# A change to a kernel

A Trainium2 kernel in raw Bass. Each change is traced through the code before it is run; then its result is given, and at the end why.

## The inputs

From the reference program:

~~~python
D_MODEL = 1024
BATCH = 1
SEQ = 256
DEPTH = 1
GRID_W = 64
CTX_LEN = 256
D_MIX = D_MODEL
HEAD_DIM = 64
RW_W = D_MIX // 4
RW_H = RW_W // HEAD_DIM
RW_DH = HEAD_DIM
RW_LW = 64
RW_LA = 64
RW_LG = 128
NA_W = D_MIX // 2
NA_H = NA_W // HEAD_DIM
NA_KR = 8
NA_KC = 16
SC_W = D_MIX - RW_W - NA_W
SC_K = 3
PEER_H = 8
PEER_NKEYS = 128
PEER_N = PEER_NKEYS * PEER_NKEYS
PEER_DQ = 256
PEER_TOPK = 16
PEER_CHUNK = 128
NORM_EPS = 1e-6
GN_EPS = 64e-5
NEG_INF = -1e30
IN_SPLITS = (RW_W, RW_W, RW_W, 2 * RW_LW, 2 * RW_LA, RW_LG, NA_W, NA_W, NA_W, SC_W, SC_W, SC_W)
D_IN = sum(IN_SPLITS)
DEPTH_2 = 4
N_MIXERS = 3
Q_BLK = 128
EPS = 1e-6
NEG = -1e30
FORCE = 1e4
NSA_HEADS = 16
NSA_DK = 64
NSA_KV = 4
NSA_REP = NSA_HEADS // NSA_KV
CMP_LEN = 32
CMP_STRIDE = 16
CMP_HID = 256
SEL_LEN = 64
SEL_TOPK = 16
WIN = 512
NSA_QW = NSA_HEADS * NSA_DK
NSA_KVW = NSA_KV * NSA_DK
NSA_IN = NSA_QW + 6 * NSA_KVW + 3 * NSA_HEADS
SB_HEADS = 16
SB_DH = D_MODEL // SB_HEADS
DIFF_HEADS = 8
D_FF = 2816
def setup_inputs(seed=0):
    out = dict(first_inputs(seed))
    for name, value in second_inputs(seed + 1).items():
        if name != "x":
            out[name + "_2"] = value
    return out
def setup_inputs(seed=0):
    import zlib
    import numpy as np
    out = dict(_drawn_inputs(seed))
    spreads = {}
    factors = {'norm1_g': 5.956,
     'norm2_g': 62.832,
     'rw_w_up': 61.401,
     'rw_a0': 64.0,
     'rw_k_k': 200.0,
     'rw_k_a': 64.0,
     'rw_lnx_g': 200.0,
     'na_rpb': 64.0,
     'diff_subln_g_2': 46.849,
     'rw_w0': 7.281,
     'rw_a_up': 3.614}
    for name, (base, spread) in spreads.items():
        noise = np.random.default_rng([zlib.crc32(name.encode()), seed]).standard_normal(out[name].shape)
        drawn = base * np.exp(spread * noise) if base else spread * noise
        out[name] = jnp.asarray(drawn.astype(out[name].dtype))
    for name, factor in factors.items():
        out[name] = (out[name] * factor).astype(out[name].dtype)
    return out
~~~

## The kernel

This version passes the check below. Parts that the changes do not touch are left out, as marked.

~~~python
from contextlib import ExitStack, contextmanager
import numpy as np
import concourse.bass as bass
from concourse import mybir
F32 = mybir.dt.float32
F32R = mybir.dt.float32r
U32 = mybir.dt.uint32
ALU = mybir.AluOpType
ACT = mybir.ActivationFunctionType
AX = mybir.AxisListType
P = 128
D = 1024
KD = D // P
T = 256
TT = T // P
# ... lines 16 to 22 left out
BANK = 512
# ... lines 24 to 35 left out
REST_COLS, LAYER_COLS = 4 * KD, 9 * KD
# ... lines 37 to 50 left out
        self.sem = sem
        self.base = 0
    def at(self, n):
        return self.base + n
# ... lines 55 to 58 left out
        self.sem = sem
# ... lines 60 to 78 left out
class Core:
# ... lines 80 to 90 left out
        self.w_used = ctx.enter_context(nc.semaphore("w_used"))
        self.a_loaded = [ctx.enter_context(nc.semaphore(f"a_loaded{s}")) for s in range(A_SLOTS)]
        self.a_used = ctx.enter_context(nc.semaphore("a_used"))
        self.hi_made = ctx.enter_context(nc.semaphore("w_hi_made"))
        self.lo_made = ctx.enter_context(nc.semaphore("w_lo_made"))
        self.w_issued = self.w_taken = 0
        self.split_from = self.split_issued = 0
        self.a_issued = self.a_taken = 0
    def semaphore_of(self, name):
        if name not in self.signals:
            self.signals[name] = self.retired.pop() if self.retired else Signal(
                self.ctx.enter_context(self.nc.semaphore(name)))
        return self.signals[name]
    def retire(self, **counts):
        for name, n in counts.items():
            signal = self.signals.pop(name)
            signal.passed(n)
            self.retired.append(signal)
# ... lines 109 to 114 stand in the diff
        pe.wait_ge(self.w_loaded[n % W_SLOTS], (turn + (n // W_SLOTS + 1)) * 16)
    def issue_w(self, sp, take):
        total = self.w_stream.shape[0]
        upto = min(self.w_taken + take + W_SLOTS, total)
        n = self.w_issued
        if n < W_SLOTS:
            for n in range(0, W_SLOTS):
                sp.dma_start(self.ring[:, n, :], self.w_stream[n]).then_inc(self.w_loaded[n], 16)
            n = W_SLOTS
        turns = (upto - n) // W_SLOTS
        if turns > 1:
            with sp.Fori(0, turns, 1) as i:
                for s in range(W_SLOTS):
                    sp.wait_ge(self.w_used, i * W_SLOTS + (n + s - W_SLOTS + 1))
                    src = self.w_stream[bass.ds(i * W_SLOTS + (n + s), 1), :, :]
                    sp.dma_start(self.ring[:, (n + s) % W_SLOTS, :],
                                 src.rearrange("a p n -> p (a n)")).then_inc(
                                     self.w_loaded[(n + s) % W_SLOTS], 16)
# ... lines 133 to 175 left out
    def ring_dots(self, dve, n, cond_row, cols, each):
        for b in each:
# ... lines 178 to 180 left out
            last = dve.tensor_tensor_reduce(rows, rows, cond_row, 1.0, 0.0, ALU.mult, ALU.add, cols[:, b:b + 1])
            if b == 1:
                last.then_inc(self.w_used, 1)
    def load_w(self, sp, n, turn=0):
        sp.wait_ge(self.w_used, turn * W_SLOTS + (n - W_SLOTS + 1))
        src = self.w_stream[bass.ds(turn * W_SLOTS + n, 1), :, :]
        sp.dma_start(self.ring[:, n % W_SLOTS, :], src.rearrange("a p n -> p (a n)")).then_inc(
            self.w_loaded[n % W_SLOTS], 16)
    def load_a(self, sp, n, turn=0):
        sp.wait_ge(self.a_used, turn * A_SLOTS + (n - A_SLOTS + 1))
        src = self.a_stream[bass.ds(turn * A_SLOTS + (n - A_BASE), 1), :, :]
        sp.dma_start(self.a_ring[:, n % A_SLOTS, :], src.rearrange("a p n -> p (a n)")).then_inc(
            self.a_loaded[n % A_SLOTS], 16)
    def mod_dots(self, dve, n, cond_row, cols):
        dve.wait_ge(self.a_loaded[n % A_SLOTS], (n // A_SLOTS + 1) * 16)
        for b in range(2):
            rows = self.a_ring[:, n % A_SLOTS, b * D:(b + 1) * D]
            last = dve.tensor_tensor_reduce(rows, rows, cond_row, 1.0, 0.0, ALU.mult, ALU.add, cols[:, b:b + 1])
# ... lines 199 to 201 left out
        return eng.activation(out, in_, ACT.Copy, scale=scale)
# ... lines 203 to 207 left out
def wide(ap, n):
    return bass.AP(ap.tensor, ap.offset, [list(x) for x in ap.ap] + [[0, n]])
def shape_columns(core, dve, layer, cols, subs):
    for s in subs:
        dve.tensor_copy(core.shift[:, s, :], cols[:, s, 0, :])
        last = dve.scalar_tensor_tensor(out=core.gain[:, s, :], in0=cols[:, s, 1, :], scalar=1.0,
# ... lines 214 to 218 left out
class Tail:
    def __init__(self, core, ctx, post, pre, order, room=None):
        self.core, self.post, self.pre, self.order = core, post, pre, order
# ... lines 222 to 237 left out
    def post_square(self, act, t, half, n):
        core = self.core
        act.wait_ge(self.y_ready.sem, self.y_ready.at(2 * t + half + 1))
        square = self.ss[:, 0, t, half:half + 1]
        act.activation(self.junk[:, half * BANK:(half + 1) * BANK], core.y[:, 2 * t + half, :], ACT.Square,
# ... lines 243 to 251 left out
        core = self.core
# ... lines 253 to 260 left out
        core = self.core
# ... lines 262 to 272 left out
    def scalar(self, act):
        core = self.core
        act.preload_act_table_set("sqrt_and_others")
        seen = [0] * TT
        for i, (t, half) in enumerate(self.order if self.n_post else ()):
            act.wait_ge(self.y_ready.sem, self.y_ready.at(i + 1))
            square = self.ss[:, 0, t, half:half + 1]
            act.activation(self.junk[:, half * BANK:(half + 1) * BANK], core.y[:, 2 * t + half, :], ACT.Square,
# ... lines 281 to 295 left out
        core = self.core
# ... lines 297 to 304 left out
        core = self.core
# ... lines 306 to 309 left out
    def vector(self, dve):
        core = self.core
# ... lines 312 to 314 left out
        for i, (t, half) in enumerate(self.order if self.n_post else ()):
            part = slice(half * BANK, (half + 1) * BANK)
# ... lines 317 to 329 left out
    def scale_rows(self, dve, t, n):
        core = self.core
# ... lines 332 to 335 left out
        for half in range(2):
            part = slice(half * BANK, (half + 1) * BANK)
            dve.tensor_scalar(self.xn[:, t, part], core.x[:, t, part], self.rate[:, 1, t:t + 1], None,
                              ALU.mult).then_inc(self.xn_made.sem, 1)
    def gated(self, dve, t, half, n):
        core = self.core
        part = slice(half * BANK, (half + 1) * BANK)
# ... lines 343 to 347 left out
        core = self.core
# ... lines 349 to 363 left out
        core, done = self.core, self.core.dve_steps.done
# ... lines 365 to 370 left out
    def warm(self, pe, n):
        core = self.core
        row = core.ones_r[:, 0:1]
        for _ in range(n):
            pe.matmul(core.y[:, 0, :], core.ones_r[:], bass.AP(row.tensor, row.offset, [list(row.ap[0]), [0, BANK]]),
                      start=True, stop=True)
    def tensor(self, pe, warm=WARM):
        core = self.core
# ... lines 379 to 438 left out
    core.split_issued = splits.stop
    tail.passed()
FF_TURNS = (FF_STEPS - 3) // 2
MOD_SHARES = ((28, KD), (20, 2 * KD))
def ffn_stage(core, mod_part, post, pre):
# ... lines 444 to 448 left out
    layer, part = mod_part or (0, 0)
    n_mod = MOD_ITEMS // 2 if mod_part is not None else 0
    n_cols, n_gates = MOD_SHARES[part]
    cols = slice(MOD_SHARES[0][0] * part, MOD_SHARES[0][0] * part + n_cols)
    gate_chunks = slice(KD * part, KD * part + n_gates)
# ... lines 454 to 465 left out
    with ExitStack() as ctx:
# ... lines 467 to 481 left out
        def _(sp):
# ... lines 483 to 491 left out
            for m in range(core.w_issued, w_to):
# ... lines 493 to 497 left out
                elif off == 0 and 0 <= pair < (n_mod - A_SLOTS) // 2:
# ... lines 499 to 515 left out
        def _(pe):
# ... lines 517 to 528 left out
            def down_half(s, t, half):
                halves = [w.rearrange("p (m k) n -> p m (k n)", m=2) for w in core.w_halves(down_item(s))]
                for m in range(2):
                    last = in_three(pe, core.y[:, 2 * t + half, :],
                                    [h[:, s % 2, m, t * P:(t + 1) * P] for h in hid],
                                    [w[:, m, half * BANK:(half + 1) * BANK] for w in halves],
# ... lines 535 to 607 left out
        def _(dve):
# ... lines 609 to 618 left out
            def mods(s):
                if s == 0:
                    dve.wait_ge(cond_made.sem, cond_made.at(1))
                for c in (4 * s, 4 * s + 2):
                    dst = core.mod_cols[:, cols][:, c:c + 2] if c < n_cols else gate_cols[:, c - n_cols:c - n_cols + 2]
                    core.mod_dots(dve, a0 + c // 2, cond_row[:], dst)
            def finish_mods():
# ... lines 626 to 630 left out
                done(dve, dve.tensor_tensor(core.mod_cols[:, cols], core.mod_cols[:, cols], bias[:, 0:n_cols], ALU.add))
# ... lines 632 to 657 left out
    core.split_issued = splits.stop
def projections(core, items, units, side=None, split=True, ahead=S_AHEAD, tables=(), led=0, consts=(), beside=None):
# ... lines 660 to 733 left out
    core.split_issued = splits.stop if split else core.split_issued
# ... lines 735 to 737 left out
def across(core, src, item, out, scale=1.0):
    def half(m):
        return (P, lambda w, h, k: w[:, k, m * P:(m + 1) * P], lambda w, h, k: h[:, k, :])
    return (item, [half(0), half(1)], src,
            lambda eng, is_act, bank: put(eng, is_act, out, bank.rearrange("p (m n) -> p m n", m=2), scale))
def along(core, src, item, out, cols=WN):
    def half(t):
        return (P, lambda w, h, k: h[:, k, t * P:(t + 1) * P], lambda w, h, k: w[:, k, :])
    return (item, [half(0), half(1)], src,
            lambda eng, is_act, bank: put(eng, is_act, out,
                                          bank.rearrange("p (t n) -> p t n", t=TT)[:, :, 0:cols]))
def across_twice(core, src, item, out):
    item, halves, _, _ = across(core, src, item, None)
    def copies(eng, is_act, bank):
        pairs = bank.rearrange("p (m n) -> p m n", m=2)
# ... lines 753 to 762 left out
def out_projection(core, src, ahead=S_AHEAD, post=None, pre=None, room=None):
# ... lines 764 to 821 left out
    core.split_issued = splits.stop
LOGITS = 2 * BANK
L_BUFS = 3
HALVES = (slice(0, DH), slice(DH, 2 * DH))
SCORES_AHEAD = 2
def attention(core, ctx, mixer, split=True):
# ... lines 828 to 835 left out
    n_pairs, ways = mixer.pairs, mixer.value_ways
    with ExitStack() as inner:
        L = core.sb(inner, "logits", [P, L_BUFS, mixer.width])
        pT = core.sb(inner, "probs_T", [P, 2, mixer.turned_width])
# ... lines 840 to 846 left out
        def _(pe):
            def score(p):
                if p >= mixer.score_bufs:
                    pe.wait_ge(logits.sem, logits.at(p - mixer.score_bufs + 1))
                for last in mixer.score(pe, p):
                    last.then_inc(scored.sem, 1)
            def turn(p):
                if mixer.weighs:
                    pe.wait_ge(weighed.sem, weighed.at(p + 1))
                else:
                    pe.wait_ge(raised.sem, raised.at(p + 1))
                if p >= mixer.turn_bufs:
                    pe.wait_ge(copied.sem, copied.at(p - mixer.turn_bufs + 1))
                if mixer.turns_in_out and p >= 2:
                    pe.wait_ge(out.sem, out.at(p - 1))
                mixer.turn(pe, p, L[:, p % L_BUFS, :]).then_inc(turned.sem, 1)
            def value(p):
                pe.wait_ge(copied.sem, copied.at(p + 1))
                if p >= 2:
                    pe.wait_ge(out.sem, out.at(p - 1))
                for last in mixer.value(pe, p, pT[:, p % 2, :]):
# ... lines 868 to 880 stand in the diff
                core.split_lo(pool, n)
            mixer.beside(pool)
        @block.scalar
        def _(act):
            for n in splits:
                core.split_hi(act, n)
            if not mixer.primes:
                act.preload_act_table_set("exp_and_others")
            mixer.prepare_act(act)
            def prime(p):
                act.wait_ge(scored.sem, scored.at(2 * (p + 1)))
                if p >= 2:
                    act.wait_ge(logits.sem, logits.at(p - 1))
                mixer.prime(act, p).then_inc(primed.sem, 1)
            def exps(p):
                act.wait_ge(logits.sem, logits.at(p + 1))
                b = p % L_BUFS
                mixer.exps(act, p, L[:, b, :], mx[:, b, :], sums[:, b, :]).then_inc(raised.sem, 1)
            def copy(p):
# ... lines 900 to 902 left out
                mixer.copies(act, p, pT[:, p % 2, :]).then_inc(copied.sem, 1)
            def copy_out(p):
                act.wait_ge(valued.sem, valued.at(ways * (p + 1)))
                mixer.out(act, p).then_inc(out.sem, 1)
            if mixer.primes:
                act.preload_act_table_set("natural_log_exp_and_others")
                prime(0)
            for p in range(n_pairs + 2):
                if mixer.primes and p + 1 < n_pairs:
                    prime(p + 1)
                if p < n_pairs:
                    exps(p)
                if 1 <= p <= n_pairs:
# ... lines 916 to 919 left out
        def _(dve):
            def logit(p):
# ... lines 922 to 924 left out
                if mixer.primes:
                    dve.wait_ge(primed.sem, primed.at(p + 1))
                b = p % L_BUFS
                mixer.logits(dve, p, L[:, b, :], mx[:, b, :]).then_inc(logits.sem, 1)
            def weigh(p):
                dve.wait_ge(raised.sem, raised.at(p + 1))
                b = p % L_BUFS
                mixer.weigh(dve, p, L[:, b, :], sums[:, b, :]).then_inc(weighed.sem, 1)
            mixer.prepare(dve, L)
            if mixer.tables and not mixer.masked_scores:
                dve.wait_ge(tables.sem, tables.at(16 * mixer.tables))
            logit(0)
            for p in range(n_pairs):
                if p + 1 < n_pairs:
                    logit(p + 1)
                if mixer.weighs:
                    weigh(p)
    core.split_issued = splits.stop if split else core.split_issued
    scored.passed(2 * n_pairs)
    valued.passed(ways * n_pairs)
    for s in (logits, raised, turned, copied, out):
        s.passed(n_pairs)
    if mixer.weighs:
        weighed.passed(n_pairs)
    if mixer.primes:
        primed.passed(n_pairs)
    tables.passed(16 * mixer.tables)
def causal(t):
    return (t + 1) * P
def alibi(core, h, t):
    return core.alibi[:, h, T - causal(t):T]
class Pairs:
# ... lines 957 to 962 stand in the diff
    turn_bufs = 2
    value_ways = 2
    def at(self, p):
        pair, t = p // TT, p % TT
        return pair, t, slice(t * P, (t + 1) * P), causal(t)
    def bank(self, p, half):
        return self.core.ps[:, 2 * (p % self.score_bufs) + half, :]
    def out_bank(self, p):
        return self.core.ps[:, 6 + p % 2, 0:P]
    def prepare(self, dve, L):
        pass
    def prepare_act(self, act):
        pass
    def beside(self, pool):
        pass
    def finish_maxima(self, dve, mx, last):
        self.core.dve_steps.done(dve, last)
        return dve.tensor_scalar(mx, mx, -1.0, None, ALU.mult)
# ... lines 981 to 986 stand in the diff
    cmp_at = 4 * T
    width = 4 * T + DH
    turned_width = 2 * BANK + P
    def __init__(self, core, ctx):
        self.core = core
        self.qT = core.sb(ctx, "qT", [P, KD, T])
        self.ksT = core.sb(ctx, "ksT", [P, NSA_KV, T])
        self.kwT = core.sb(ctx, "kwT", [P, NSA_KV, T])
        self.vs = core.sb(ctx, "vs", [P, TT, NSA_KV * DH])
        self.vw = core.sb(ctx, "vw", [P, TT, NSA_KV * DH])
        self.gate = core.sb(ctx, "gate", [P, TT, 3 * NSA_HEADS])
        self.kcmpT = core.sb(ctx, "kcmpT", [P, NSA_KV, N_CMP])
        self.vcmp = core.sb(ctx, "vcmp", [DH, NSA_KV, 2 * DH])
        self.oT = core.sb(ctx, "oT", [P, KD, T])
    def prepare(self, dve, L):
        self.core.dve_steps.done(dve, dve.memset(L[:, :, self.cmp_at:], 0.0))
        tables = self.core.semaphore_of("attention_tables")
        dve.wait_ge(tables.sem, tables.at(32))
    def cmp(self, L, half):
        return L[:, self.cmp_at + half * CMP_ROWS:self.cmp_at + half * CMP_ROWS + N_CMP]
    def score(self, pe, p):
        pair, t, tok, n = self.at(p)
        g = pair // 2
        for i, keys in enumerate((self.ksT, self.kwT)):
            for half, part in enumerate(HALVES):
                pe.matmul(self.bank(p, half)[:, i * T:i * T + n], self.qT[part, pair, tok], keys[part, g, 0:n],
# ... lines 1013 to 1015 left out
    def logits(self, dve, p, L, mx):
        core = self.core
        pair, t, _, n = self.at(p)
        for half in range(2):
            h = 2 * pair + half
            for i in range(2):
                c = (2 * half + i) * T
                dve.tensor_tensor_reduce(L[:, c:c + n], self.bank(p, half)[:, i * T:i * T + n], alibi(core, h, t),
# ... lines 1024 to 1028 left out
        _, _, _, n = self.at(p)
# ... lines 1030 to 1036 left out
    def weigh(self, dve, p, L, sums):
        core = self.core
        pair, t, _, n = self.at(p)
# ... lines 1040 to 1042 left out
        rates = bass.AP(sums.tensor, sums.offset, [list(sums.ap[0]), [3, 2], [1, 2], [0, n]])
# ... lines 1044 to 1050 left out
        core = self.core
        _, t, _, _ = self.at(p)
# ... lines 1053 to 1060 left out
    def copies(self, act, p, pT):
        core = self.core
        _, t, _, _ = self.at(p)
        m = 2 * (t + 1) * P
        act.activation(pT[:, 0:2 * BANK].rearrange("p (a n) -> p a n", a=2)[:, :, 0:m], core.ps[:, 4:6, 0:m], ACT.Copy)
        rows = CMP_ROWS + N_CMP
        return act.activation(pT[0:rows, 2 * BANK:], core.ps[0:rows, 6 + p % 2, P:2 * P], ACT.Copy)
    def value(self, pe, p, pT):
        pair, t, _, _ = self.at(p)
        g = pair // 2
        O = self.out_bank(p)
        rows = CMP_ROWS + N_CMP
        pe.matmul(O, self.vcmp[0:rows, g, :], pT[0:rows, 2 * BANK:], start=True, stop=False)
        lasts = [None, None]
        for i, v in enumerate((self.vs, self.vw)):
            for j in range(t + 1):
                for half, part in enumerate(HALVES):
                    at = half * BANK + (i * (t + 1) + j) * P
                    lasts[half] = pe.matmul(O[part], v[:, j, g * DH:(g + 1) * DH], pT[:, at:at + P], start=False,
                                            stop=(i == 1 and j == t))
        return lasts
    def out(self, act, p):
        pair, _, tok, _ = self.at(p)
        return act.activation(self.oT[:, pair, tok], self.out_bank(p), ACT.Copy)
# ... lines 1085 to 1090 stand in the diff
    def __init__(self, core, ctx, lam_init):
        self.core = core
        self.lam_init = lam_init
        self.keep = 1.0 - lam_init
        self.lam_in = core.sb(ctx, "lam_in", [P, 4, DH])
        self.lam_s = core.sb(ctx, "lam_s", [P, 2])
        self.lam_junk = core.sb(ctx, "lam_junk", [P, 2, DH])
        self.qT = core.sb(ctx, "qT", [P, DIFF_HEADS, T])
        self.kT = core.sb(ctx, "kT", [P, DIFF_HEADS, T])
        self.v = core.sb(ctx, "v", [P, TT, D])
        self.lam = core.sb(ctx, "lam", [P, 1])
        self.ss = core.sb(ctx, "diff_ss", [P, TT, DIFF_HEADS])
        self.sq = core.sb(ctx, "sq", [P, TT, D])
        self.o = core.sb(ctx, "o", [P, TT, D])
        self.lam_sums, self.lam_exps = core.semaphore_of("diff_sums"), core.semaphore_of("diff_exps")
    def at(self, p):
        t, h = divmod(p, DIFF_HEADS)
        return h, t, slice(t * P, (t + 1) * P), causal(t)
# ... lines 1109 to 1124 left out
    def score(self, pe, p):
        h, _, tok, n = self.at(p)
        return [pe.matmul(self.bank(p, half)[:, 0:n], self.qT[part, h, tok], self.kT[part, h, 0:n],
                          start=True, stop=True) for half, part in enumerate(HALVES)]
    def logits(self, dve, p, L, mx):
        core = self.core
        h, t, _, n = self.at(p)
        for half in range(2):
            last = dve.tensor_tensor_reduce(L[:, half * T:half * T + n], self.bank(p, half)[:, 0:n],
# ... lines 1134 to 1137 left out
        _, _, _, n = self.at(p)
# ... lines 1139 to 1143 left out
        core = self.core
        _, _, _, n = self.at(p)
# ... lines 1146 to 1153 left out
        core = self.core
        _, t, _, _ = self.at(p)
        for j in range(t + 1):
            last = pe.transpose(core.ps[:, 4 + p % 2, j * P:(j + 1) * P], L[:, j * P:(j + 1) * P], core.ident[:])
        return last
    def copies(self, act, p, pT):
        _, _, _, n = self.at(p)
        return act.activation(pT[:, 0:n], self.core.ps[:, 4 + p % 2, 0:n], ACT.Copy)
    def value(self, pe, p, pT):
        h, t, _, _ = self.at(p)
        for j in range(t + 1):
            last = pe.matmul(self.out_bank(p), pT[:, j * P:(j + 1) * P], self.v[:, j, h * P:(h + 1) * P],
                             start=(j == 0), stop=(j == t))
        return [last]
    def out(self, act, p):
        h, t, _, _ = self.at(p)
        act.activation(self.sq[:, t, h * P:(h + 1) * P], self.out_bank(p), ACT.Square, accum_out=self.ss[:, t, h:h + 1])
        return act.activation(self.o[:, t, h * P:(h + 1) * P], self.out_bank(p), ACT.Copy)
class Stick(Pairs):
# ... lines 1173 to 1178 stand in the diff
    turned_width = 2 * T
    def __init__(self, core, ctx):
        self.core = core
        self.qT = core.sb(ctx, "qT", [P, KD, T])
        self.kT = core.sb(ctx, "kT", [P, KD, T])
        self.v = core.sb(ctx, "v", [P, TT, D])
        self.oT = core.sb(ctx, "oT", [P, KD, T])
        self.soft = core.sb(ctx, "soft", [P, 2, 2, T])
        self.scan = core.sb(ctx, "scan", [P, 2, T])
        self.after = core.sb(ctx, "after", [P, P])
    def scores_of(self, p, n):
        b = 2 * (p % 2)
        return self.core.ps[:, b:b + 2, 0:n]
    def score(self, pe, p):
        pair, _, tok, n = self.at(p)
        if p == 0:
            loaded = self.core.semaphore_of("tables_in")
            pe.wait_ge(loaded.sem, loaded.at(16 * self.tables))
        for half, part in enumerate(HALVES):
            pe.matmul(self.bank(p, half)[:, 0:n], self.qT[part, pair, tok], self.kT[part, pair, 0:n],
                      start=True, stop=False)
        return [pe.matmul(self.bank(p, half)[:, tok], self.core.ident[:], self.after[:], start=False, stop=True)
                for half in range(2)]
    def prime(self, act, p):
        _, _, _, n = self.at(p)
# ... lines 1204 to 1209 left out
        core = self.core
        _, _, _, n = self.at(p)
        soft, scan = self.soft[:, p % 2, :, 0:n], self.scan[:, :, 0:n]
        L = L.rearrange("p (a n) -> p a n", a=2)
        S = self.scores_of(p, n)
# ... lines 1215 to 1222 left out
        _, _, _, n = self.at(p)
        both = L.rearrange("p (a n) -> p a n", a=2)[:, :, 0:n]
        return act.activation(both, both, ACT.Exp)
    def turn(self, pe, p, L):
        core = self.core
        _, t, _, _ = self.at(p)
# ... lines 1229 to 1235 left out
        _, _, _, n = self.at(p)
        return act.activation(pT[:, 0:2 * n], self.core.ps[:, 4 + p % 2, 0:2 * n], ACT.Copy)
    def value(self, pe, p, pT):
        pair, t, _, _ = self.at(p)
# ... lines 1240 to 1249 left out
        pair, _, tok, _ = self.at(p)
# ... lines 1251 to 1257 left out
        core.alibi = core.sb(ctx, "alibi", [P, NSA_HEADS, T])
# ... lines 1259 to 1290 left out
def build_blocks(dve, blk, srcT, pe_col, i, taps):
    for c in taps:
        for up in range(2):
            part = slice(up * DH, (up + 1) * DH)
# ... lines 1295 to 1299 left out
def compress(core, n, blk, w2, srcT, pe_col):
# ... lines 1301 to 1303 left out
    built = core.semaphore_of("cmp_blocks_built")
# ... lines 1305 to 1307 left out
    with ExitStack() as ctx:
# ... lines 1309 to 1314 left out
        def _(dve):
            build_blocks(dve, blk, srcT, pe_col, 1, range(CMP_LEN // 2)).then_inc(built.sem, 1)
# ... lines 1317 to 1319 left out
            for i in range(2):
# ... lines 1321 to 1323 left out
                else:
                    for half, part in enumerate(HALVES):
                        rows = slice(half * CMP_ROWS, half * CMP_ROWS + N_CMP)
                        dve.tensor_copy(n.vcmp[rows, :, part],
                                        core.ps[0:N_CMP, 5, 0:NSA_KV * DH].rearrange("p (g n) -> p g n", g=NSA_KV))
        @block.scalar
        def _(act):
            gate = n.gate[:]
            core.act_steps.done(act, act.activation(gate, gate, ACT.Sigmoid))
            for i in range(2):
                act.wait_ge(hid.sem, hid.at(i + 1))
                for m in range(2):
                    last = act.activation(hT[:, i, m, :], core.ps[:, 2 * i + m, 0:nb], ACT.Gelu_apprx_tanh)
                last.then_inc(act_h.sem, 1)
                if i == 0:
                    for item in splits:
                        core.split_hi(act, item)
        @block.tensor
        def _(pe):
# ... lines 1343 to 1351 stand in the diff
                            last = pe.matmul(core.ps[:, 2 * i + m, 0:nb], w[:, k, m * P:(m + 1) * P],
                                             blk[:, i, part * KD + k, :],
                                             start=(part == 0 and k == 0), stop=(part == 1 and k == KD - 1))
                    last.then_inc(core.w_used, 1)
                pe.wait_ge(core.w_used, item + 1)
                pe.sem_inc(hid.sem, 1)
            for i in range(2):
                pe.wait_ge(act_h.sem, act_h.at(i + 1))
                if i == 0:
                    pe.wait_ge(consts.sem, consts.at(32))
                    for half in range(2):
                        for m in range(2):
                            last = pe.matmul(core.ps[half * DH:(half + 1) * DH, 4, 0:nb], w2[:, 0, m, :],
                                             hT[:, 0, m, :], start=(m == 0), stop=(m == 1))
                else:
                    for g in range(NSA_KV):
                        for m in range(2):
                            last = pe.matmul(core.ps[0:N_CMP, 5, g * DH:(g + 1) * DH],
# ... lines 1370 to 1375 stand in the diff
    for s in (hid, act_h, outs):
        s.passed(2)
def stick_stage(core):
    with ExitStack() as ctx:
        n = Stick(core, ctx)
        units = [across(core, core.h_split, i, n.qT[:, 2 * i:2 * i + 2, :], DH ** -0.5) for i in range(4)]
        units += [across(core, core.h_split, 4 + i, n.kT[:, 2 * i:2 * i + 2, :]) for i in range(4)]
        units += [along(core, core.h_split, 8 + i, n.v[:, :, i * WN:(i + 1) * WN]) for i in range(4)]
        projections(core, 12, units, tables=[(n.after[:], "after")], led=LEAD)
        attention(core, ctx, n)
        out_projection(core, n.oT, 1, 1, 2, [flat(n.qT), flat(n.kT), flat(n.v)])
def diff_stage(core, layer):
    nc = core.nc
    lam_init = 0.8 - 0.6 * float(np.exp(-0.3 * layer))
    consts = core.semaphore_of("diff_consts")
    ss, roots = core.semaphore_of("diff_squares"), core.semaphore_of("diff_roots")
    normed, turned = core.semaphore_of("diff_normed"), core.semaphore_of("diff_turned")
    gained = core.semaphore_of("diff_gained")
    with ExitStack() as ctx:
        n = Diff(core, ctx, lam_init)
        core.alibi = core.sb(ctx, "alibi", [P, NSA_HEADS, T])
# ... lines 1397 to 1401 left out
        projections(core, 12, units, tables=[(core.alibi[:], "alibi")], led=LEAD,
                    consts=[(n.lam_in[:].rearrange("p n d -> p (n d)"), lam_dram.partition_broadcast(P), consts),
                            (g[:], core.io["subln_g"], consts)])
# ... lines 1405 to 1443 left out
def second_block(core):
    taken = {"nsa": 0}
    with ExitStack() as ctx:
        core.start_splits(ctx)
        core.mod_cols = core.sb(ctx, "mod_cols", [P, 6 * KD])
        core.ones_r = core.sb(ctx, "ones_r", [P, P], F32R)
        core.cmp_bias = core.sb(ctx, "cmp_bias", [P, NSA_HEADS, TT, N_CMP])
        core.cmp_valid = core.sb(ctx, "cmp_valid", [P, TT, N_CMP])
        tables = core.semaphore_of("attention_tables")
        with core.nc.Block() as block:
# ... lines 1454 to 1458 left out
            def _(dve):
                ones = core.ones[:, 0:1]
                dve.tensor_copy(core.ones_r[:], bass.AP(ones.tensor, ones.offset, [list(ones.ap[0]), [0, P]]))
        pre_stage(core, 0)
        for layer, kind in enumerate(MIXERS):
# ... lines 1464 to 1468 left out
            elif kind == "stick":
# ... lines 1470 to 1502 left out
    after = np.where(np.arange(P)[None, :] < q, np.float32(0.0), np.float32(NEG))
    return {"alibi": alibi, "cmp_bias": cmp_bias, "cmp_valid": cmp_valid, "after": after,
            "ident": np.eye(P, dtype=np.float32)}
def second_layout(a):
    w = []
    nsa = 0
    for layer, kind in enumerate(MIXERS):
        w += ffn_items(a["ffn_w1_2"][layer, 0], a["ffn_w2_2"][layer, 0])
        if kind == "nsa":
            cols = a["nsa_w_in_2"][nsa]
            main = NSA_HEADS * DH + 6 * NSA_KV * DH
            q, kc, vc, ks, vs, kw, vw = np.split(cols[:, :main], [1024 + 256 * i for i in range(6)], 1)
            gates = cols[:, main:].reshape(D, NSA_HEADS, 3)[:, :, [1, 2, 0]].reshape(D, 3 * NSA_HEADS)
# ... lines 1516 to 1525 left out
    cols = np.concatenate([groups[s, kind] for s in range(3) for kind in range(2)])
    split = MOD_SHARES[0][0] * P
    turn = np.concatenate([cols[:split], groups[0, 2], cols[split:], groups[1, 2], groups[2, 2]])
# ... lines 1529 to 1548 left out
CHUNK = 64
# ... lines 1550 to 1555 left out
def backwards(ap):
    (step, n), = ap.ap[1:]
    return bass.AP(ap.tensor, ap.offset + step * (n - 1), [list(ap.ap[0]), [-step, n]])
def spread(ap, n):
    return bass.AP(ap.tensor, ap.offset, [list(ap.ap[0]), [0, n]] + [list(x) for x in ap.ap[1:]])
# ... lines 1561 to 1598 left out
def rw_tile_stage(core, rw, a, t, mods):
# ... lines 1600 to 1606 left out
    with ExitStack() as ctx:
# ... lines 1608 to 1629 left out
        def part(d):
            return slice(d * DH, (d + 1) * DH)
        def hd(h):
            return slice(h * DH, (h + 1) * DH)
        def map_bank(d, c):
            return (4 * d + 3, RW_W) if c == d else (4 * d + 2, 0)
        tok = slice(t * P, (t + 1) * P)
        first = core.w_taken
        def dots(dve, upto):
            while mods.done_here < upto:
                i, b = divmod(mods.done_here, 2)
                at = 2 * (PROJ_ITEMS + TILE_ITEMS * t + i)
                core.ring_dots(dve, first + i, mods.row[:], mods.cols[:, at:at + 2], (b,))
# ... lines 1643 to 1678 left out
        def _(dve):
# ... lines 1680 to 1708 left out
            for g in range(groups):
                for d in range(2):
                    dve.wait_ge(w["tri"][d].sem, w["tri"][d].at(2 * g + 2))
                    mask = rw.masks[:, d, g, :]
                    every = bass.AP(mask.tensor, mask.offset, [list(mask.ap[0]), [0, 2], [0, RW_H], list(mask.ap[1])])
# ... lines 1714 to 1747 left out
            for d in range(2):
# ... lines 1749 to 1755 left out
                if is_x:
                    x = t - TT
                    for c in range(2):
                        bank, at = map_bank(d, c)
                        ch = slice(c * CHUNK, (c + 1) * CHUNK)
                        dve.tensor_tensor(rw.qT[part(d), x, :, ch], heads(core.ps[part(d), bank, at:at + RW_W]),
# ... lines 1762 to 1769 left out
        def _(pe):
# ... lines 1771 to 1793 left out
            for g in range(groups):
                pe.wait_ge(s["turn1_out"].sem, s["turn1_out"].at(3 + g))
                for i in (2 * g, 2 * g + 1):
                    src, dst = ((1, 0), (2, 0), (1, 3), (2, 3))[i]
                    for h in range(RW_H):
                        at = (i % 2) * RW_W + h * DH
                        for d, c in ((0, 0), (1, 1), (0, 1), (1, 0)):
                            ch = slice(c * CHUNK, (c + 1) * CHUNK)
# ... lines 1802 to 1805 left out
            def by_chunk(dst, stationary, moving, done):
                for h in range(RW_H):
                    for c in range(2):
                        ch = slice(c * CHUNK, (c + 1) * CHUNK)
# ... lines 1810 to 1838 left out
            for d in range(2):
                pe.wait_ge(w["mg_out"][d].sem, w["mg_out"][d].at(1))
                if is_x:
                    for h in range(RW_H):
                        for c in range(2):
                            ch = slice(c * CHUNK, (c + 1) * CHUNK)
                            bank, at = map_bank(d, c)
                            pe.matmul(core.ps[part(d), bank, at + h * DH:at + (h + 1) * DH], mg[ch, d, h, 0:DH],
                                      tri[ch, d, 2, h, :], start=True, stop=True)
                    for h in range(RW_H):
                        for c in range(2):
                            ch = slice(c * CHUNK, (c + 1) * CHUNK)
                            pe.matmul(core.ps[ch, 4 * d + 3, hd(h)], tri[ch, d, 3, h, :], a.v[ch, t, hd(h)],
                                      start=True, stop=False)
                        for c in range(2):
                            ch = slice(c * CHUNK, (c + 1) * CHUNK)
                            pe.matmul(core.ps[ch, 4 * d + 3, hd(h)], tri[ch, d, 2, h, :], mg[ch, d, h, DH:P],
                                      start=False, stop=True)
                for h in range(RW_H):
                    for c in range(2):
                        ch = slice(c * CHUNK, (c + 1) * CHUNK)
                        pe.matmul(core.ps[part(d), 4 * d + c, hd(h)], mg[ch, d, h, 0:DH], bx[ch, 0, h, d, :],
                                  start=True, stop=True)
                for h in range(RW_H):
                    for c in range(2):
                        ch = slice(c * CHUNK, (c + 1) * CHUNK)
                        dst = core.ps[part(d), 4 * d + c, RW_W + h * DH:RW_W + (h + 1) * DH]
                        pe.matmul(dst, bx[ch, 1, h, d, :], a.v[ch, t, hd(h)], start=True, stop=False)
                    for c in range(2):
                        ch = slice(c * CHUNK, (c + 1) * CHUNK)
# ... lines 1869 to 1883 left out
def rw_chain_stage(core, rw, m):
# ... lines 1885 to 1891 left out
    def part(d):
        return slice(d * DH, (d + 1) * DH)
    with nc.Block() as block:
# ... lines 1895 to 1911 left out
        def _(pe):
            pe.transpose(core.y[0:in_rest, 0, 0:P], m.cols[:].rearrange("p v k -> p (v k)"), core.ident[:])
# ... lines 1914 to 2019 left out
GRID = 64
NA_KC = 16
PROJ1 = 14
class Mod1:
    def __init__(self, core, ctx):
        self.gain = core.sb(ctx, "gain1", [P, 2, KD])
        self.shift = core.sb(ctx, "shift1", [P, 2, KD])
        self.cols = core.sb(ctx, "cols1", [P, 4, KD])
def opening_stage(core, m, cond_rows, hT, hcT, xn, xc, rows, loads):
# ... lines 2029 to 2033 left out
    roots, scaled = core.semaphore_of("open_roots"), core.semaphore_of("open_scaled")
# ... lines 2035 to 2038 left out
    with ExitStack() as ctx:
# ... lines 2040 to 2046 left out
        def _(sp):
# ... lines 2048 to 2057 left out
            for row, name in zip(cond_rows, ("cond1_row", "cond2_row")):
                sp.dma_start(row[:], core.io[name].partition_broadcast(P)).then_inc(rows_in.sem, 16)
# ... lines 2060 to 2062 left out
        def _(act):
# ... lines 2064 to 2073 left out
            act.activation(rows[:, 0:2 * BANK].rearrange("p (c n) -> p c n", c=2), core.ps[0:2, 0:2, :],
# ... lines 2075 to 2081 left out
            for row in cond_rows:
                act.activation(row[:], row[:], ACT.Silu)
        @block.vector
        def _(dve):
# ... lines 2086 to 2103 left out
            dve.tensor_copy(rows[:, 2 * BANK:].rearrange("p (c n) -> p c n", c=2),
# ... lines 2105 to 2119 left out
        def _(pe):
# ... lines 2121 to 2131 left out
            for k in range(KD):
                pe.wait_ge(core.a_loaded[k % A_SLOTS], (k // A_SLOTS + 1) * 16)
                for c in range(M_COLS // BANK):
                    last = pe.matmul(core.ps[0:2, c, :], cond[:, k, :],
                                     core.a_ring[:, k % A_SLOTS, c * BANK:(c + 1) * BANK],
# ... lines 2137 to 2147 left out
    core.retire(x_in=16, ctx_in=16, ident_in=16, cond_in=16, mod1_consts=32, cond_rows_in=48, cond_made=1,
                open_means=2, open_roots=2, open_scaled=2 * TT, open_turned=KD, open_kept=KD // 2,
                open_rows_out=2, open_cols_in=1, open_shaped=1)
# ... lines 2151 to 2164 left out
def first_projections(core, a, hT, hcT, side):
    def unit_g(item):
        return (item, [(P, lambda w, h, k: w[:, k, 0:P], lambda w, h, k: h[:, k, :])], [hT],
                lambda eng, is_act, bank: put(eng, is_act, a.gT[:], bank[:, 0:T]))
# ... lines 2169 to 2181 left out
    projections(core, PROJ1, units, side, split=False)
class Neighbours(Pairs):
# ... lines 2184 to 2188 left out
        self.core, self.a, self.outT = core, a, outT
# ... lines 2190 to 2209 left out
    def score(self, pe, p):
        pair, _, tok, _ = self.at(p)
        return [pe.matmul(self.bank(p, half), self.a.qT[part, pair, tok], self.a.kT[part, pair, :],
                          start=True, stop=True) for half, part in enumerate(HALVES)]
    def logits(self, dve, p, L, mx):
        pair, t, _, _ = self.at(p)
        for half in range(2):
            S = self.bank(p, half)
# ... lines 2218 to 2231 left out
        both = L.rearrange("p (a n) -> p a n", a=2)
        return dve.tensor_tensor(both, both, wide(sums[:, 0:2], 2 * T), ALU.mult)
    def turn(self, pe, p, L):
        core = self.core
# ... lines 2236 to 2243 left out
        pair, _, _, _ = self.at(p)
# ... lines 2245 to 2254 left out
        pair, _, tok, _ = self.at(p)
        return act.activation(self.outT[:, 2 + pair, tok], self.out_bank(p), ACT.Copy)
def mask_neighbours(core, pool, bias, loaded):
    pool.wait_ge(loaded.sem, loaded.at(16))
    for half in range(P // GRID):
        part = slice(half * GRID, (half + 1) * GRID)
# ... lines 2261 to 2271 left out
        attention(core, ctx, Neighbours(core, ctx, a, outT), split=False)
# ... lines 2273 to 2292 left out
    core.retire(rw_consts=RW_CONSTS)
def mixed_stage(core, m):
# ... lines 2295 to 2297 left out
    with ExitStack() as ctx:
# ... lines 2299 to 2303 left out
        def _(dve):
            do = lambda ins: core.dve_steps.done(dve, ins)
            dve.wait_ge(rows_in.sem, rows_in.at(16))
            for i in range(2 * TT):
                t, part = i // 2, slice((i % 2) * BANK, (i % 2 + 1) * BANK)
# ... lines 2309 to 2364 left out
def peer_stage(core, m):
# ... lines 2366 to 2377 left out
    with ExitStack() as ctx:
# ... lines 2379 to 2425 left out
        def _(pool):
            for n in range(EXPERTS):
# ... lines 2428 to 2437 left out
                pool.indirect_dma_start(rows(slot), None, core.io["experts"],
                                        bass.IndirectOffsetOnAxis(ap=idx[:, n // UNIT, at:at + 1], axis=0)).then_inc(
                                            landed[slot].sem, 16)
        @block.tensor
        def _(pe):
# ... lines 2443 to 2467 left out
            for b in range(BATCHES):
                for n in range(PER_BATCH * b, PER_BATCH * (b + 1)):
# ... lines 2470 to 2473 left out
                    for half in range(2):
                        last = pe.matmul(core.y[:, 2 * t + half, :], diag[:, b % G_BATCHES, n % PER_BATCH, :],
                                         rows(n % G_SLOTS)[:, D + half * BANK:D + (half + 1) * BANK],
# ... lines 2477 to 2516 left out
        def _(dve):
            def choose(h):
# ... lines 2519 to 2522 left out
                def top16(values, out, out_i, n):
                    for half in range(2):
                        cols = slice(8 * half, 8 * half + 8)
                        for r in range(n):
                            last = dve.max(out[:, r, cols], values[:, r, :])
# ... lines 2528 to 2530 left out
                        for r in range(n):
                            last = dve.max_index(out_i[:, r, cols], out[:, r, cols], values[:, r, :])
# ... lines 2533 to 2535 left out
                        if half == 0:
                            for r in range(n):
                                last = dve.match_replace(values[:, r, :], out[:, r, cols], values[:, r, :], -3e38)
# ... lines 2539 to 2618 left out
            def finish(t, batches):
                dve.wait_ge(pe_freed.sem, pe_freed.at(rows_of_pe(PER_BATCH * batches)))
                dve.wait_ge(dve_freed.sem, dve_freed.at(rows_of_dve(PER_BATCH * batches)))
                for half in range(2):
                    part = slice(half * BANK, (half + 1) * BANK)
# ... lines 2624 to 2659 left out
class Modulation:
    def __init__(self, core, ctx):
        self.row = core.sb(ctx, "cond2_row", [P, D])
        self.cols = core.sb(ctx, "mod_cols1", [P, REST_COLS + LAYER_COLS])
# ... lines 2664 to 2666 left out
        self.core, self.m = core, m
        self.last_item = core.w_taken + RW_ITEMS
    def finish(self, dve):
        core, m, cols = self.core, self.m, self.cols
# ... lines 2671 to 2673 left out
        done(dve, dve.tensor_tensor(cols[:], cols[:], self.bias[:], ALU.add))
        rest = cols[:, 0:REST_COLS].rearrange("p (v k) -> p v k", v=4)
        by_sub = cols[:, REST_COLS:].rearrange("p (s a k) -> p s a k", s=3, a=3)
        shape_columns(core, dve, 0, by_sub, range(3))
        dve.tensor_tensor(core.gate_cols[:], by_sub[:, :, 2, :], core.norm_post[:], ALU.mult)
        done(dve, dve.tensor_copy(m.cols[:], rest))
        dve.scalar_tensor_tensor(out=m.cols[:, 2, :], in0=rest[:, 2, :], scalar=1.0, in1=self.g[:],
                                 op0=ALU.add, op1=ALU.mult)
def first_block(core):
    with ExitStack() as ctx:
        m = Mod1(core, ctx)
        core.hT = core.sb(ctx, "hT", [P, KD, T])
        with ExitStack() as s1:
# ... lines 2687 to 2694 left out
            cols, bias, g = mods.cols, mods.bias, mods.g
# ... lines 2696 to 2709 left out
            opening_stage(core, m, (cond_row, mods.row), core.hT, hcT, room[:, 0], room[:, 1],
# ... lines 2711 to 2717 left out
            def work(dve):
                dve.wait_ge(core.a_used, MOD1_FIRST)
                for i in range(PROJ_ITEMS):
                    row = cond_row[:] if 2 * i < REST_COLS else mods.row[:]
                    core.mod_dots(dve, MOD1_FIRST + i, row, cols[:, 2 * i:2 * i + 2])
# ... lines 2723 to 2738 left out
        core.h2 = core.sb(ctx, "h2", [P, TT, D])
        core.final_g = core.sb(ctx, "final_g", [P, D])
# ... lines 2741 to 2743 left out
def first_layout(a):
# ... lines 2745 to 2754 left out
    row, col = tok // GRID, tok % GRID
    dr = row[None, :] - row[:, None] + 7
# ... lines 2757 to 2763 left out
    row = s % CHUNK
    for d in range(2):
        before = (s > t) if d else (s < t)
        cums[:, d, 0] = ((before | (s == t)) & same) * np.float32(LOG_DECAY)
        cums[:, d, 1] = (before & same) * np.float32(LOG_DECAY)
        before = (row > col) if d else (row < col)
        masks[:, d, 0] = before
        masks[:, d, 1] = before | (row == col)
        for level in range(LEVELS):
            half = 1 << level
            masks[:, d, 2 + level] = before & (row // (2 * half) == col // (2 * half)) & (row // half != col // half)
# ... lines 2775 to 2778 left out
    small = {
# ... lines 2780 to 2786 left out
        "rw_masks": masks, "rw_cums": cums, "rw_eye": (row == col).astype(np.float32), "chunk_sum": chunk_sum,
# ... lines 2788 to 2835 left out
def build_program(nc, io, out, mod_rows):
    with ExitStack() as ctx:
        core = Core(nc, ctx)
        core.mod_rows = mod_rows
        core.gates_in = core.semaphore_of("gates_in")
        core.io = io
        core.w_stream, core.a_stream = io["w_stream"], io["a_stream"]
        core.m_stream, core.t_stream = io["m_stream"], io["t_stream"]
        core.ps = ctx.enter_context(nc.psum_tensor("ps", [P, BANKS, BANK], F32))
        core.y = core.ps[:, 4:8, :]
        core.ring = core.sb(ctx, "w_ring", [P, W_SLOTS, ITEM])
        core.x = core.sb(ctx, "x", [P, TT, D])
        core.cond = core.sb(ctx, "cond2", [P, KD])
        core.ident = core.sb(ctx, "identity", [P, P])
        core.ones = core.sb(ctx, "ones", [P, 1])
        core.eps = core.sb(ctx, "eps", [P, 1])
        core.shift = core.sb(ctx, "shift", [P, 3, KD])
        core.gain = core.sb(ctx, "gain", [P, 3, KD])
        core.gate_cols = core.sb(ctx, "gate_cols", [P, 3, KD])
        core.norm_pre = core.sb(ctx, "norm_pre", [P, DEPTH, 3, KD])
        core.norm_post = core.sb(ctx, "norm_post", [P, 3, KD])
        core.gates = core.sb(ctx, "gates", [P, 3, D])
# ... lines 2858 to 2878 left out
~~~

## The check

Each version is built for the chip and then run in the instruction-level simulator with its race detector on. The run must end, and the outputs must be finite and agree with the reference within bounds. A version can fail by a data race, a semaphore race, a deadlock, NaN or inf, wrong values, a read of memory that it has not written, or a refusal by the build. The simulator fills memory that was never written with NaN and refuses most reads of bytes that still belong to an earlier tile.

## Change 1, to the kernel above

~~~diff
--- before.py
+++ after.py
@@ -109,6 +109,15 @@
     def sb(self, ctx, name, shape, dtype=F32, side=None):
         self.serial += 1
         return ctx.enter_context(self.nc.sbuf_tensor(f"{name}_{self.serial}", shape, dtype, side=side))
+    def keep_busy(self, pe, n, bank, cols=slice(0, T)):
+        if not n:
+            return
+        row = self.ones_r[:, 0:1]
+        out = self.ps[:, bank, cols]
+        for _ in range(n):
+            pe.matmul(out, self.ones_r[:],
+                      bass.AP(row.tensor, row.offset, [list(row.ap[0]), [0, cols.stop - cols.start]]),
+                      start=True, stop=True)
     def w_item(self, n):
         return self.ring[:, n % W_SLOTS, :].rearrange("p (k n) -> p k n", k=KD)
     def w_wait(self, pe, n, turn=0):
@@ -868,13 +877,17 @@
                     last.then_inc(valued.sem, 1)
             for p in range(SCORES_AHEAD):
                 score(p)
+                core.keep_busy(pe, mixer.fill_scores[p], 7)
             for p in range(n_pairs):
                 if p + SCORES_AHEAD < n_pairs:
                     score(p + SCORES_AHEAD)
                 if p >= 1:
                     value(p - 1)
+                core.keep_busy(pe, mixer.fill_steps if p else mixer.fill_first, 4)
                 turn(p)
+            core.keep_busy(pe, mixer.fill_last, 0)
             value(n_pairs - 1)
+            core.keep_busy(pe, mixer.fill_last, 0)
         @block.gpsimd
         def _(pool):
             for n in splits:
@@ -957,6 +970,8 @@
     primes = False
     weighs = True
     masked_scores = False
+    fill_scores = (0, 0)
+    fill_steps = fill_first = fill_last = 0
     tables = 0
     turns_in_out = False
     score_bufs = 2
@@ -981,6 +996,8 @@
 class NSA(Pairs):
     tables = 1
     turns_in_out = True
+    fill_scores = (6, 8)
+    fill_last = 4
     score_bufs = 1
     turn_bufs = 1
     pairs = NSA_HEADS // 2 * TT
@@ -1085,6 +1102,8 @@
 class Diff(Pairs):
     tables = 1
     value_ways = 1
+    fill_scores = (0, 3)
+    fill_first = 8
     pairs = DIFF_HEADS * TT
     width = 2 * T
     turned_width = T
@@ -1173,6 +1192,10 @@
     primes = True
     weighs = False
     masked_scores = True
+    fill_scores = (0, 3)
+    fill_steps = 3
+    fill_first = 6
+    fill_last = 4
     tables = 1
     pairs = D // P * TT
     width = 2 * T
@@ -1343,9 +1366,10 @@
             for i in range(2):
                 for part in range(2):
                     item = first + 2 * i + part
+                    if i == 1 and part == 0:
+                        core.keep_busy(pe, 8, 7, slice(0, BANK))
+                        pe.wait_ge(built.sem, built.at(1))
                     core.w_wait(pe, item)
-                    if i == 1 and part == 0:
-                        pe.wait_ge(built.sem, built.at(1))
                     w = core.w_item(item)
                     for k in range(KD):
                         for m in range(2):
@@ -1370,6 +1394,7 @@
                                              hT[:, 1, m, g * N_CMP:(g + 1) * N_CMP], w2[:, 1, m, :],
                                              start=(m == 0), stop=(m == 1))
                 last.then_inc(outs.sem, 1)
+            core.keep_busy(pe, 2, 7, slice(0, BANK))
     core.split_issued = splits.stop
     consts.passed(32)
     built.passed(1)
~~~

### Trace

**Step 1. The hunks in order.**
- `keep_busy`: `n` filler matmuls, `start=True, stop=True`, stationary `ones_r` [128,128] F32R, moving `ones_r[:, 0:1]` with step 0; output `ps[:, bank, cols]`, all 128 partitions, default columns 0:256. No wait, no increment.
- `attention`, PE: fillers into bank 7 after each early `score`, into bank 4 before each `turn(p)`, into bank 0 before and after the last `value`.
- `Pairs`: all counts 0.
- `NSA`: `fill_scores = (6, 8)`, `fill_last = 4`.
- `Diff`: `(0, 3)`, `fill_first = 8`.
- `Stick`: `(0, 3)`, `fill_steps = 3`, `fill_first = 6`, `fill_last = 4`.
- `compress`: 8 fillers into bank 7, columns 0:512, then the `built` wait, now ahead of `w_wait`.
- `compress` end: 2 fillers into bank 7.

**Step 2. Operands and the name `ones_r`.** The output is fp32 PSUM, 256 or 512 columns, one bank. The operand pair has the form of `warm`. `ones_r` is written in `second_block` by `dve.tensor_copy(core.ones_r[:], ...)` in its opening block, before `pre_stage`. `Neighbours` runs `attention` in the first block, where `ones_r` is not yet set. It inherits zero counts and `if not n: return` comes before `self.ones_r`, so the name is never touched there. `fill_scores[p]` is indexed by p = 0, 1, which fits a pair.

**Step 3. Bank 7 after the early scores.** Bank 7 is `out_bank(p)` for odd p. Outside NSA its first printed reader is `out(1)`, behind `valued`, which `value(1)` raises far later in the PE stream. For NSA, `copies` reads `ps[0:rows, 6 + p % 2, P:2 * P]` at p = 1, after `turn(1)`, also later. The Trainium skill (PSUM — Partial Sum Buffer) states that matmuls start and complete in program order, so the later real writes land after the fillers. The printed value matmuls of NSA and Diff open with `start=True`. Stick's `value` and `out` are mostly left out. Readers of bank 7 from the preceding stage are left out as well. Nothing printed collides here.

**Step 4. Bank 4 for Diff and NSA.** NSA has both counts 0. Diff fills only at p = 0, 8 matmuls, before `turn(0)`; the first `copies` of bank 4 follows `turn(0)`. For p ≥ 1 `fill_steps` is 0. Closed for both.

**Step 5. Bank 4 for Stick: the accesses.** `pairs = D // P * TT` = 16. The printed Stick attributes do not set `turn_bufs`, so `turn_bufs = 2`. ScalarE reads
`act.activation(pT[:, 0:2 * n], self.core.ps[:, 4 + p % 2, 0:2 * n], ACT.Copy)` and raises `copied`. With `t = p % TT`, even p gives n = 128, so `copies(p)` for even p reads bank 4, columns 0:256, all partitions. The filler writes `ps[:, 4, 0:256]`, the same bytes, on every trip whatever the parity of p. The question: is each filler ordered after the last read of bank 4 and before the next real write?

**Step 6. Stick's loop by hand.**
- p = 0: `score(2)`, 6 fillers in bank 4, `turn(0)` into bank 4. No earlier read. Safe.
- p = 1: `score(3)`, `value(0)` with `pe.wait_ge(copied.sem, copied.at(p + 1))` at its p = 0, so `copied` ≥ 1 and `copies(0)` has finished with bank 4. Then 3 fillers into bank 4, then `turn(1)` into bank 5. The read is complete before the filler.
- p = 2: `value(1)` waits `copied` ≥ 2. ScalarE issues `copy` in rising p and each increment rides on the copying instruction, so `copies(0)` and `copies(1)` are done. Fillers into bank 4, then `turn(2)` overwrites bank 4; `copies(2)` follows `turn(2)`.
- p = 8: `value(7)` waits `copied` ≥ 8; the last read of bank 4 was `copies(6)`. Safe.
- p = 9: `value(8)` waits `copied` ≥ 9, which is `copies(8)`, the read of bank 4.
- p = 15: `value(14)` waits `copied` ≥ 15, which is `copies(14)`, the last read of bank 4.

On odd trips the wait inside `value(p - 1)` is exactly the one needed. The waits at the head of `copy` are left out. The body of Stick's `turn` is left out too; `copies` reading bank `4 + p % 2` fixes where it writes. No collision follows on bank 4.

**Step 7. Bank 0 before the last `value`, NSA.** `score_bufs = 1`, so `bank(p, half)` is 0 or 1 for every p. VectorE reads them in `logits(p)`. The filler follows `turn(15)`, which waits `weighed.at(16)`. `weigh(15)` waits `raised.at(16)`, raised by `exps(15)`, which waits `logits.at(16)`, the increment on the instruction `logits(15)` returns. `finish_maxima` puts a `done` wait on the last reduce ahead of that instruction. Whether NSA's `logits` returns it is left out, but `score(p)` already overwrites these banks on the same `logits` count. By the printed chain, the last read of bank 0 precedes the filler. Where the compressed scores sit is left out; they are read before the same increment.

**Step 8. Bank 0 for Stick.** `scores_of` uses `b = 2 * (p % 2)`: p = 15 uses banks 2 and 3, and bank 0 last held p = 14. Its readers are `prime(14)` and `logits(14)`. `turn(15)` waits `raised.at(16)`; `exps(15)` waits `logits.at(16)`, which counts `logits(14)`, and that waited `primed.at(15)`. Both readers have finished. `exps` touches only `L`.

**Step 9. Bank 0 after the last `value`.** `valued` is attached to the value matmuls, so no count moves. Still in flight are `out(14)` and `out(15)`; for NSA they read `out_bank`, banks 6 and 7. Stick's `out` is left out. The fillers are the last PE instructions of the block, with no semaphore. How the next stage's first engine access to bank 0 is ordered against them is not printed; PE writes there follow in program order.

**Step 10. `compress`.** Printed banks: hidden sums in `2 * i + m` = 0 to 3, outputs in 4 and 5. Bank 7 has no printed user. The first fillers fall between the groups of i = 0 (closed with `stop` at part 1, k = 7) and i = 1, so no open group shares the bank, and the Trainium skill (PSUM — Partial Sum Buffer) limits the clearing by a first matmul to the output's own bank. Swapping the `built` wait and `w_wait`: `built` comes from VectorE's first instruction group, with no wait on PE, and both waits still precede the matmuls of the item. `last.then_inc(outs.sem, 1)` is attached before the closing fillers, so `outs` still counts 2.

**Step 11. Accumulation in attention.** Stick's score groups open and close inside `score`, NSA's value group inside `value`; no filler lands between. No SBUF or PSUM space is added.

**Step 12. Weighing.** No printed line leads to a fault. The riskiest new access is Stick's write of `ps[:, 4, 0:256]` on odd trips, against `copies(p - 1)`; `pe.wait_ge(copied.sem, copied.at(p + 1))` in `value` closes it. The remaining doubt is a race at stage edges or in the omitted mixer bodies. The forecast is that the version passes.

Verdict before the run: it passes the check (chance of passing: 77 in 100).

### Result

The version passed the check. It also gave the right result on a Trainium2 chip.

## Why change 1 passed

A near version failed with a data race:

~~~text
PsumBankConflict: PSUM bank conflict (core 0): Activation READ(ps) and the earlier PE WRITE(ps) both use PSUM bank 7, partitions 0-31, and nothing orders them: the earlier instruction is PE instruction #5258 and engine Activation is only synchronized with PE instructions through #5254.
Prior Instruction I-11750 :  PE Matmult out=[dt.float32@ps_set+3840:[[4096, 128], [1, 256]]] in=[dt.float32r@ones_r_131_set:[[128, 128], [0, 256]], dt.float32r@ones_r_131_set:[[128, 128], [1, 128]]] start_tensor_calc=True stop_tensor_calc=True tile_size=(128, 128) tile_position=(0, 0) 
[cut]
~~~

From that version to this one (the hunks that bear on the fault; 4 others are left out):

~~~diff
--- before.py
+++ after.py
@@ -110,9 +110,9 @@
         self.serial += 1
         return ctx.enter_context(self.nc.sbuf_tensor(f"{name}_{self.serial}", shape, dtype, side=side))
-    def keep_busy(self, pe, n, cols=slice(2 * P, BANK)):
+    def keep_busy(self, pe, n, bank, cols=slice(0, T)):
         if not n:
             return
         row = self.ones_r[:, 0:1]
-        out = self.ps[:, 7, cols]
+        out = self.ps[:, bank, cols]
         for _ in range(n):
             pe.matmul(out, self.ones_r[:],
@@ -878,19 +878,15 @@
             for p in range(SCORES_AHEAD):
                 score(p)
-                core.keep_busy(pe, mixer.fill_scores[p])
+                core.keep_busy(pe, mixer.fill_scores[p], 7)
             for p in range(n_pairs):
                 if p + SCORES_AHEAD < n_pairs:
-                    if p:
-                        core.keep_busy(pe, mixer.fill_steps[p % TT])
                     score(p + SCORES_AHEAD)
                 if p >= 1:
-                    if p + SCORES_AHEAD >= n_pairs:
-                        core.keep_busy(pe, mixer.fill_last)
                     value(p - 1)
-                elif mixer.fill_first:
-                    core.keep_busy(pe, mixer.fill_first)
+                core.keep_busy(pe, mixer.fill_steps if p else mixer.fill_first, 4)
                 turn(p)
-            core.keep_busy(pe, mixer.fill_last)
+            core.keep_busy(pe, mixer.fill_last, 0)
             value(n_pairs - 1)
+            core.keep_busy(pe, mixer.fill_last, 0)
         @block.gpsimd
         def _(pool):
~~~

The fragile place is the filler inside the attention loop, where ScalarE reads PSUM on every trip. The deciding rule comes from the Trainium skill (PSUM — Partial Sum Buffer): two engines in one bank and quadrant collide even on different columns. The message applies that rule.

The near version always wrote `self.ps[:, 7, cols]`, by default with `cols=slice(2 * P, BANK)`. The offset 3840 = 7 × 512 + 256 with 256 columns matches that default. Bank 7 holds `out_bank(p)` for odd p, columns 0:128. The message does not name the reading instruction. `out` of an odd p reads bank 7, and so does NSA's `copies` of an odd p; either one can run while fillers issued after the matmul it waits on are still writing that bank. The four-instruction gap from #5254 to #5258 would fit `fill_last = 4`, though the near version's counts are not printed.

Here the loop filler is `core.keep_busy(pe, mixer.fill_steps if p else mixer.fill_first, 4)`, placed after `value(p - 1)`. Its wait `pe.wait_ge(copied.sem, copied.at(p + 1))` means the last copy out of bank 4 has finished. The next copy follows a later `turn`, and matmuls complete in program order. The `fill_last` fillers use bank 0, behind the wait in `turn(15)` that chains back to `logits`. The `fill_scores` fillers still write bank 7, but they are issued before the loop, ahead of every matmul that raises `valued` or `turned`.

The trace in hindsight. Step 6 decided it: on every trip from p = 1 the `copied` wait in `value(p - 1)` precedes the bank 4 filler. Step 3 closed the remaining bank 7 fillers of `attention` by their place before the loop, the bank in which the near version failed. Steps 3, 6, 7, 9 and 10 rested partly on left-out lines: Stick's `value`, `out` and `turn`, NSA's `logits`, the stage edges, and other users of bank 7 in `compress`. The run with the race detector settles those doubts for the check: no unordered access was reported at the stage edges or in the omitted bodies.

To carry over. When filler matmuls are added into a PSUM bank, list every ScalarE or VectorE access to that bank, whatever its columns. Inside one block, find a PE wait that closes any previous access by those engines before the filler, and check that any next one waits on an increment that shows the filler complete, such as one on the filler or on a matmul issued after it.
